# Filler matmuls on the tensor engine, in the opening modulation phase and around expert routing, to hold its clock up

A Trainium2 kernel in raw Bass, reviewed for correctness before it was run.

## The reference

~~~python
import jax, jax.numpy as jnp
from jax import lax
import numpy as np
D_MODEL = 1024
BATCH = 1
SEQ = 512
DEPTH = 2
HEAD_DIM = 64
BLOCK = 128
EPS = 1e-6
FOX_HEADS = 4
MLA_HEADS = 4
MLA_Q_RANK = 256
MLA_KV_RANK = 128
MLA_NOPE_DIM = 64
MLA_ROPE_DIM = 32
MLA_V_DIM = 64
ROPE_THETA = 10000.0
SWA_HEADS = 4
SWA_KV_HEADS = 2
WINDOW = 128
DSA_HEADS = 4
DSA_IDX_HEADS = 8
DSA_IDX_DIM = 32
DSA_TOPK_MAX = 256
N_ALIBI = SWA_HEADS + DSA_HEADS
N_EXPERTS = 16
N_GROUPS = 4
EXPERTS_PER_GROUP = N_EXPERTS // N_GROUPS
TOP_K_EXPERTS = 2
D_EXPERT = 256
IN_SIZES = (
    FOX_HEADS * HEAD_DIM, FOX_HEADS * HEAD_DIM, FOX_HEADS * HEAD_DIM, FOX_HEADS,
    MLA_Q_RANK, MLA_KV_RANK, MLA_ROPE_DIM,
    SWA_HEADS * HEAD_DIM, SWA_KV_HEADS * HEAD_DIM, SWA_KV_HEADS * HEAD_DIM,
    DSA_HEADS * HEAD_DIM, HEAD_DIM, HEAD_DIM,
    DSA_IDX_HEADS * DSA_IDX_DIM, DSA_IDX_DIM, DSA_IDX_HEADS,
)
N_IN = sum(IN_SIZES)
D_MIX = FOX_HEADS * HEAD_DIM + MLA_HEADS * MLA_V_DIM + SWA_HEADS * HEAD_DIM + DSA_HEADS * HEAD_DIM
kernel_name = 'hybrid_fox_mla_swa_dsa_moe_block'
def rmsnorm(x, g):
    xf = x.astype(jnp.float32)
    y = xf * lax.rsqrt(jnp.mean(xf * xf, axis=-1, keepdims=True) + EPS)
    return (y * g.astype(jnp.float32)).astype(x.dtype)
def rope(x, pos):
    half = x.shape[-1] // 2
    inv = ROPE_THETA ** (-jnp.arange(half, dtype=jnp.float32) / half)
    ang = pos.astype(jnp.float32)[:, None] * inv[None, :]
    cos = jnp.cos(ang)[None, :, None, :]
    sin = jnp.sin(ang)[None, :, None, :]
    x1 = x[..., :half].astype(jnp.float32)
    x2 = x[..., half:].astype(jnp.float32)
    return jnp.concatenate([x1 * cos - x2 * sin, x2 * cos + x1 * sin], axis=-1).astype(x.dtype)
def causal_block_attention(q, k, v, log_forget=None):
    B, S, H, Dq = q.shape
    nb = S // BLOCK
    scale = Dq ** -0.5
    key_pos = jnp.arange(S)
    cum = None if log_forget is None else jnp.cumsum(log_forget.astype(jnp.float32), axis=1).swapaxes(1, 2)
    def one_block(i):
        start = i * BLOCK
        q_pos = start + jnp.arange(BLOCK)
        qi = lax.dynamic_slice_in_dim(q, start, BLOCK, axis=1)
        s = jnp.einsum('bqhd,bkhd->bhqk', qi, k, preferred_element_type=jnp.float32) * scale
        if cum is not None:
            ci = lax.dynamic_slice_in_dim(cum, start, BLOCK, axis=2)
            s = s + ci[..., :, None] - cum[..., None, :]
        causal = key_pos[None, :] <= q_pos[:, None]
        s = jnp.where(causal[None, None], s, -jnp.inf)
        p = jax.nn.softmax(s, axis=-1)
        return jnp.einsum('bhqk,bkhd->bqhd', p.astype(v.dtype), v)
    out = lax.map(one_block, jnp.arange(nb))
    return out.swapaxes(0, 1).reshape(B, S, H * v.shape[-1])
def sliding_window_sink_attention(q, k, v, sinks, slopes):
    B, S, Hq, Dh = q.shape
    Hkv = k.shape[2]
    G = Hq // Hkv
    nb = S // BLOCK
    scale = Dh ** -0.5
    qb = q.reshape(B, nb, BLOCK, Hkv, G, Dh)
    kb = k.reshape(B, nb, BLOCK, Hkv, Dh)
    vb = v.reshape(B, nb, BLOCK, Hkv, Dh)
    pad = ((0, 0), (1, 0), (0, 0), (0, 0), (0, 0))
    k_band = jnp.concatenate([jnp.pad(kb, pad)[:, :-1], kb], axis=2)
    v_band = jnp.concatenate([jnp.pad(vb, pad)[:, :-1], vb], axis=2)
    s = jnp.einsum('bnqhgd,bnkhd->bnhgqk', qb, k_band, preferred_element_type=jnp.float32) * scale
    qi = jnp.arange(BLOCK)[:, None]
    kj = jnp.arange(2 * BLOCK)[None, :]
    dist = qi - kj + BLOCK
    key_pos = jnp.arange(nb)[:, None, None] * BLOCK - BLOCK + kj[None]
    valid = (dist >= 0)[None] & (dist < WINDOW)[None] & (key_pos >= 0)
    alibi = slopes.astype(jnp.float32).reshape(Hkv, G, 1, 1) * dist.astype(jnp.float32)
    s = s - alibi
    s = jnp.where(valid[None, :, None, None], s, -jnp.inf)
    sink_col = jnp.broadcast_to(sinks.astype(jnp.float32).reshape(1, 1, Hkv, G, 1, 1), s.shape[:-1] + (1,))
    p = jax.nn.softmax(jnp.concatenate([s, sink_col], axis=-1), axis=-1)[..., :-1]
    out = jnp.einsum('bnhgqk,bnkhd->bnqhgd', p.astype(v.dtype), v_band)
    return out.reshape(B, S, Hq * Dh)
def dsa_attention(q, k, v, q_idx, k_idx, w_idx, slopes):
    B, S, H, Dh = q.shape
    top_k = min(DSA_TOPK_MAX, S // 4)
    nb = S // BLOCK
    scale = Dh ** -0.5
    key_pos = jnp.arange(S)
    w_idx = w_idx.astype(jnp.float32) * (DSA_IDX_HEADS ** -0.5) * (DSA_IDX_DIM ** -0.5)
    gather = jax.vmap(lambda table, idx: table[idx])
    slopes = slopes.astype(jnp.float32)
    def one_block(i):
        start = i * BLOCK
        q_pos = start + jnp.arange(BLOCK)
        qi = lax.dynamic_slice_in_dim(q, start, BLOCK, axis=1)
        qii = lax.dynamic_slice_in_dim(q_idx, start, BLOCK, axis=1)
        wi = lax.dynamic_slice_in_dim(w_idx, start, BLOCK, axis=1)
        idx_logits = jnp.einsum('bqhe,bke->bqhk', qii, k_idx, preferred_element_type=jnp.float32)
        score = jnp.einsum('bqh,bqhk->bqk', wi, jax.nn.relu(idx_logits))
        causal = key_pos[None, :] <= q_pos[:, None]
        score = jnp.where(causal[None], score, -jnp.inf)
        _, sel = lax.top_k(score, top_k)
        k_sel = gather(k, sel)
        v_sel = gather(v, sel)
        logits = jnp.einsum('bqhd,bqkd->bhqk', qi, k_sel, preferred_element_type=jnp.float32) * scale
        dist = (q_pos[None, :, None] - sel).astype(jnp.float32)
        logits = logits - slopes[None, :, None, None] * dist[:, None]
        ok = (sel <= q_pos[None, :, None])[:, None]
        logits = jnp.where(ok, logits, -jnp.inf)
        p = jax.nn.softmax(logits, axis=-1)
        return jnp.einsum('bhqk,bqkd->bqhd', p.astype(v.dtype), v_sel)
    out = lax.map(one_block, jnp.arange(nb))
    return out.swapaxes(0, 1).reshape(B, S, H * Dh)
def hybrid_mixer(h, w_in, b_forget, g_q_mla, w_q_up, g_kv_mla, w_kv_up, sinks, w_out):
    B, S, _ = h.shape
    pos = jnp.arange(S)
    alibi = 2.0 ** (-jnp.arange(1, N_ALIBI + 1, dtype=jnp.float32) * (8.0 / N_ALIBI))
    proj = jnp.einsum('bsd,dn->bsn', h, w_in)
    split_points = np.cumsum(IN_SIZES)[:-1].tolist()
    (a_q, a_k, a_v, a_f, b_cq, b_ckv, b_kr, c_q, c_k, c_v,
     d_q, d_k, d_v, d_qi, d_ki, d_wi) = jnp.split(proj, split_points, axis=-1)
    log_f = jax.nn.log_sigmoid(a_f.astype(jnp.float32) + b_forget.astype(jnp.float32))
    out_a = causal_block_attention(a_q.reshape(B, S, FOX_HEADS, HEAD_DIM),
                                   a_k.reshape(B, S, FOX_HEADS, HEAD_DIM),
                                   a_v.reshape(B, S, FOX_HEADS, HEAD_DIM), log_f)
    q_full = jnp.einsum('bsr,rn->bsn', rmsnorm(b_cq, g_q_mla), w_q_up).reshape(B, S, MLA_HEADS, MLA_NOPE_DIM + MLA_ROPE_DIM)
    kv_full = jnp.einsum('bsr,rn->bsn', rmsnorm(b_ckv, g_kv_mla), w_kv_up).reshape(B, S, MLA_HEADS, MLA_NOPE_DIM + MLA_V_DIM)
    q_nope, q_rot = q_full[..., :MLA_NOPE_DIM], q_full[..., MLA_NOPE_DIM:]
    k_nope, v_mla = kv_full[..., :MLA_NOPE_DIM], kv_full[..., MLA_NOPE_DIM:]
    k_rot = jnp.broadcast_to(rope(b_kr[:, :, None, :], pos), (B, S, MLA_HEADS, MLA_ROPE_DIM))
    q_mla = jnp.concatenate([q_nope, rope(q_rot, pos)], axis=-1)
    k_mla = jnp.concatenate([k_nope, k_rot], axis=-1)
    out_b = causal_block_attention(q_mla, k_mla, v_mla)
    out_c = sliding_window_sink_attention(c_q.reshape(B, S, SWA_HEADS, HEAD_DIM),
                                          c_k.reshape(B, S, SWA_KV_HEADS, HEAD_DIM),
                                          c_v.reshape(B, S, SWA_KV_HEADS, HEAD_DIM),
                                          sinks, alibi[:SWA_HEADS])
    out_d = dsa_attention(d_q.reshape(B, S, DSA_HEADS, HEAD_DIM), d_k, d_v,
                          d_qi.reshape(B, S, DSA_IDX_HEADS, DSA_IDX_DIM), d_ki, d_wi,
                          alibi[SWA_HEADS:])
    merged = jnp.concatenate([out_a, out_b, out_c, out_d], axis=-1)
    return jnp.einsum('bsm,md->bsd', merged, w_out)
def grouped_moe(h, w_router, b_router, w_gate, w_up, w_down):
    B, S, D = h.shape
    t = h.reshape(B * S, D)
    scores = jax.nn.sigmoid(jnp.einsum('td,de->te', t, w_router, preferred_element_type=jnp.float32))
    biased = scores + b_router.astype(jnp.float32)
    grouped = biased.reshape(-1, N_GROUPS, EXPERTS_PER_GROUP)
    group_score = lax.top_k(grouped, 2)[0].sum(-1)
    best_group = jnp.argmax(group_score, axis=-1)
    in_group = jax.nn.one_hot(best_group, N_GROUPS, dtype=jnp.bool_)[:, :, None]
    masked = jnp.where(in_group, grouped, -jnp.inf).reshape(-1, N_EXPERTS)
    _, expert_idx = lax.top_k(masked, TOP_K_EXPERTS)
    w = jnp.take_along_axis(scores, expert_idx, axis=1)
    w = w / jnp.sum(w, axis=-1, keepdims=True)
    gates = jnp.sum(jax.nn.one_hot(expert_idx, N_EXPERTS, dtype=jnp.float32) * w[..., None], axis=1)
    out = jnp.zeros((t.shape[0], D), jnp.float32)
    for e in range(N_EXPERTS):
        hid = jax.nn.silu(t @ w_gate[e]) * (t @ w_up[e])
        out = out + gates[:, e:e + 1] * (hid @ w_down[e]).astype(jnp.float32)
    return out.astype(h.dtype).reshape(B, S, D)
def setup_inputs(seed: int = 0) -> dict:
    key = jax.random.key(seed)
    ks = jax.random.split(key, 24)
    f32 = jnp.float32
    nrm = lambda k, shape, s: jax.random.normal(k, shape, f32) * s
    D = D_MODEL
    return {
        'x': nrm(ks[0], (BATCH, SEQ, D), 1.0),
        'c': nrm(ks[1], (BATCH, D), 1.0),
        'w_ada': nrm(ks[2], (DEPTH, D, 6 * D), 0.5 * D ** -0.5),
        'b_ada': nrm(ks[3], (DEPTH, 6 * D), 0.02),
        'g_norm1': 1.0 + nrm(ks[4], (DEPTH, D), 0.02),
        'w_in': nrm(ks[5], (DEPTH, D, N_IN), D ** -0.5),
        'b_forget': 1.0 + nrm(ks[6], (DEPTH, FOX_HEADS), 0.1),
        'g_q_mla': 1.0 + nrm(ks[7], (DEPTH, MLA_Q_RANK), 0.02),
        'w_q_up': nrm(ks[8], (DEPTH, MLA_Q_RANK, MLA_HEADS * (MLA_NOPE_DIM + MLA_ROPE_DIM)), MLA_Q_RANK ** -0.5),
        'g_kv_mla': 1.0 + nrm(ks[9], (DEPTH, MLA_KV_RANK), 0.02),
        'w_kv_up': nrm(ks[10], (DEPTH, MLA_KV_RANK, MLA_HEADS * (MLA_NOPE_DIM + MLA_V_DIM)), MLA_KV_RANK ** -0.5),
        'sinks': nrm(ks[11], (DEPTH, SWA_HEADS), 0.5),
        'w_out': nrm(ks[12], (DEPTH, D_MIX, D), D_MIX ** -0.5),
        'g_norm2': 1.0 + nrm(ks[13], (DEPTH, D), 0.02),
        'w_router': nrm(ks[14], (D, N_EXPERTS), D ** -0.5),
        'b_router': nrm(ks[15], (N_EXPERTS,), 0.01),
        'w_gate': nrm(ks[16], (DEPTH, N_EXPERTS, D, D_EXPERT), D ** -0.5),
        'w_up': nrm(ks[17], (DEPTH, N_EXPERTS, D, D_EXPERT), D ** -0.5),
        'w_down': nrm(ks[18], (DEPTH, N_EXPERTS, D_EXPERT, D), D_EXPERT ** -0.5),
        'g_final': 1.0 + nrm(ks[19], (D,), 0.02),
    }
def reference(x, c, w_ada, b_ada, g_norm1, w_in, b_forget, g_q_mla, w_q_up, g_kv_mla, w_kv_up,
              sinks, w_out, g_norm2, w_router, b_router, w_gate, w_up, w_down, g_final):
    c_act = jax.nn.silu(c)
    for l in range(DEPTH):
        mod = jnp.einsum('bd,dn->bn', c_act, w_ada[l]) + b_ada[l]
        sh1, sc1, gt1, sh2, sc2, gt2 = jnp.split(mod[:, None, :], 6, axis=-1)
        h = rmsnorm(x, g_norm1[l]) * (1.0 + sc1) + sh1
        x = x + gt1 * hybrid_mixer(h, w_in[l], b_forget[l], g_q_mla[l], w_q_up[l], g_kv_mla[l],
                                   w_kv_up[l], sinks[l], w_out[l])
        h = rmsnorm(x, g_norm2[l]) * (1.0 + sc2) + sh2
        x = x + gt2 * grouped_moe(h, w_router, b_router, w_gate[l], w_up[l], w_down[l])
    return rmsnorm(x, g_final)
_drawn_inputs = setup_inputs
def setup_inputs(seed=0):
    import zlib
    import numpy as np
    out = dict(_drawn_inputs(seed))
    spreads = {}
    factors = {'g_norm1': 2.819,
     'b_forget': 3.225,
     'g_q_mla': 8.0,
     'g_kv_mla': 4.598,
     'g_final': 8.053,
     'sinks': 8.0}
    for name, (base, spread) in spreads.items():
        noise = np.random.default_rng([zlib.crc32(name.encode()), seed]).standard_normal(out[name].shape)
        drawn = base * np.exp(spread * noise) if base else spread * noise
        out[name] = __import__('jax').numpy.asarray(drawn.astype(out[name].dtype))
    for name, factor in factors.items():
        out[name] = (out[name] * factor).astype(out[name].dtype)
    return out
~~~

## The kernel before

This version passed the check below.

Parts that the change does not touch are left out, as marked.

~~~python
import concourse.bass as bass
from concourse import mybir
import math
import numpy as np
F32 = mybir.dt.float32
I32 = mybir.dt.int32
ALU = mybir.AluOpType
ACT = mybir.ActivationFunctionType
AX = mybir.AxisListType
P = 128
SEQ, D, DEPTH = 512, 1024, 2
TT = SEQ // P
KT = D // P
HD = 64
HEADS = 4
NE, NG, FE = 16, 4, 256
EPS = 1e-6
IDX_HEADS, IDX_DIM, TOPK = 8, 32, 128
NOPE, ROPE = 64, 32
QR, KVR = 256, 128
NEG = -1e30
TAKEN = -3e38
BIG = 3e38
SIZES = [256, 256, 256, 4, 256, 128, 32, 256, 128, 128, 256, 64, 64, 256, 32, 8]
NAMES = ["aq", "ak", "av", "af", "bcq", "bckv", "bkr", "cq", "ck", "cv", "dq", "dk", "dv", "dqi", "dki", "dwi"]
OFF = {n: int(sum(SIZES[:i])) for i, n in enumerate(NAMES)}
N_IN = sum(SIZES)
CHUNKS = [("index", 360), ("dq", 384), ("bcq", 384), ("aq", 384), ("ak2", 388), ("cq", 384), ("cv", 128)]
INDEX_PARTS = [(OFF["dqi"], 288), (OFF["bkr"], 32), (OFF["bkr"] + 16, 16), (OFF["bkr"], 16), (OFF["dwi"], 8)]
CHUNK_AT = [None, OFF["dq"], OFF["bcq"], OFF["aq"], OFF["aq"] + 384, OFF["cq"], OFF["cv"]]
SLOTS, SLOT = 2, 8 * 388
ADA_SLOT = 2 * D
ROUNDS = 3
ADA_SLOTS = 3
SLOT_OF = [b % 3 for b in range(14)] + [0, 1] + [b % 2 for b in range(KT)]
HALF = P // 2
FORCED, FIRST = 4, 2
SLOTS_OF = 5
STEPS = [("L", 0, (3, 4)), ("L", 1, (0, 1)), ("H", 4, (2,)), ("H", 5, (3,)), ("H", 6, (4,)), ("L", 2, (0, 1)), ("H", 7, (2,)),
         ("H", 8, (3,)), ("L", 3, (4, 0)), ("H", 9, (1,)), ("H", 10, (2,))]
LOOP_TILE, LOOP_SLOT = 11, 3
STATIC = len(STEPS)
TILES = STATIC + 1
LOOP_AT = STATIC - 1
LAST = STATIC - 1
LAST_TILE = STEPS[LAST][1]
OTHERS = 8
MAX_TILES = TILES + OTHERS
COLUMNS = MAX_TILES + 1
ON_PE = [(2, 1), (TT - 1, 0), (TT - 1, 1)]
BACK = [(0, 0), (1, 0), (0, 1), (1, 1), (2, 0), (2, 1), (3, 0), (3, 1)]
BACK_BANK = [[0, 1, 2, 6], [3, 4, 5, 7]]
SUMS = [(0, 0), (1, 0), (0, 1), (1, 1), (2, 0), (2, 1), (3, 0), (3, 1)]
LIGHT = [r for r, (kind, _, _) in enumerate(STEPS) if kind == "L"]
# ... lines 55 to 57 left out
USERS = {q: [(r, e) for r in range(STATIC) for e, at in experts_of(r) if at == q] for q in range(SLOTS_OF)}
# ... lines 59 to 63 left out
GROUPS = "ABCD"
UNITS = [(g, i, h) for g in GROUPS for i in range(TT) for h in range(HEADS)]
QUADS = [(g, i) for g in GROUPS for i in range(TT)]
# ... lines 67 to 116 left out
def constants():
    q = np.arange(P)[:, None]
    c = np.arange(SEQ)[None, :]
    causal = np.where(c - (SEQ - P) > q, NEG, 0.0)
    dist = q - np.arange(2 * P)[None, :] + P
    window = np.where((dist >= 0) & (dist < P), 0.0, NEG)
# ... lines 123 to 125 left out
    cos = np.tile(np.cos(ang), (8, 1))
    sin = np.tile(np.concatenate([-np.sin(ang), np.sin(ang)]), (4, 1))
# ... lines 128 to 131 left out
    route = np.concatenate([np.broadcast_to(np.arange(P), (P, P)), np.triu(np.ones((P, P)), 1),
                            np.tile(np.arange(TT)[None, :] * P + q + 1, (1, 2)),
# ... lines 134 to 138 left out
    f = lambda a: np.ascontiguousarray(a, dtype=np.float32)
    return {"k_causal": f(causal), "k_window": f(window), "k_cos": f(cos), "k_sin": f(sin),
            "k_rows": f(rows), "k_ident": f(np.eye(P)), "k_route": f(route), "k_zero": f(np.zeros((P, D)))}
def trunk(nc, x_in, c_in, w_ada, b_ada, g_norm1, w_in, b_forget, g_q_mla, w_q_up, g_kv_mla, w_kv_up, sinks,
          w_out, g_norm2, w_router, b_router, w_gate, w_up, w_down, g_final,
          k_causal, k_window, k_cos, k_sin, k_rows, k_ident, k_route, k_zero, out):
    def sb(name, *shape):
        return nc.alloc_sbuf_tensor(name, [P, *shape], F32)
# ... lines 147 to 151 left out
    shared = sb("shared", rest + sum(widths) * TT)
    def part(first, *shape):
        t = shared[:, first * SEQ:(first + math.prod(shape)) * SEQ]
        return t.rearrange("p (h n) -> p h n", n=SEQ) if shape else t
    hT = part(0, KT)
    qA, kA = part(8, 2), part(10, 2)
# ... lines 158 to 168 left out
    wk_n, wk_v = sb("wk_n", 256), sb("wk_v", 256)
    ident, ones, eights = sb("ident", P), sb("ones", P), sb("eights", P)
    causal = sb("causal", SEQ)
    selmask = sb("selmask", 9 * P)
    gtB = sb("gtB", D)
# ... lines 174 to 208 left out
    ints = nc.alloc_sbuf_tensor("ints", [P, 128], I32)
# ... lines 210 to 262 left out
    mod_rows = nc.dram_tensor("mod_rows", [3, D], F32, kind="Internal").ap()
    norm_rows2 = nc.dram_tensor("norm_rows2", [SEQ, D], F32, kind="Internal").ap()
    y_rows = nc.dram_tensor("y_rows", [MAX_TILES * P, D], F32, kind="Internal").ap()
    banks = [nc.alloc_psum_tensor(f"bank{n}", [P, 512], F32) for n in range(8)]
# ... lines 267 to 269 left out
    rows_landed, shares_ready = sem("rows_landed"), sem("shares_ready")
    c_landed, c_ready, first_bias_ready = sem("c_landed"), sem("c_ready"), sem("first_bias_ready")
    first_ada_landed, first_bada_landed = [sem(f"first_ada_landed{n}") for n in range(KT)], sem("first_bada_landed")
    x_landed, crep_ready = sem("x_landed"), sem("crep_ready")
# ... lines 274 to 327 left out
    RING = 6
# ... lines 329 to 345 left out
    def ada_slot(b):
        n = SLOT_OF[b]
        return wbuf[:, KT * D + n * ADA_SLOT:KT * D + (n + 1) * ADA_SLOT] if n < 2 else shared[:, rest:rest + ADA_SLOT]
    def first_slot(k):
        flat = lambda t: t.rearrange("p h n -> p (h n)")
        return [wbuf[:, KT * D:KT * D + ADA_SLOT], wbuf[:, KT * D + ADA_SLOT:KT * D + 2 * ADA_SLOT],
                early[0], early[1], flat(hT[:, 0:4, :]), flat(hT[:, 4:8, :]),
                wbuf[:, SLOT:SLOT + 2 * D], wbuf[:, SLOT + 2 * D:SLOT + 4 * D]][k]
    MOD_COL = [16, 32, 0]
# ... lines 355 to 364 left out
    CONSTS, SMALLS = 4, 18 + 2
# ... lines 366 to 386 left out
    with nc.Block() as block:
# ... lines 388 to 646 left out
        def _(dve):
# ... lines 648 to 659 left out
            def rank(dst, src, tmp):
                full = [P, src.shape[1], 4, 4]
                tmp = tmp.rearrange("p (g j) -> p g j", j=16).rearrange("p g (a b) -> p g a b", b=4)
                mine, other = src.unsqueeze(3).to_broadcast(full), src.unsqueeze(2).to_broadcast(full)
# ... lines 664 to 667 left out
            dve.wait_ge(x_landed, 2 * 16)
            nc.vector.tensor_reduce(collect[:, :], ident[:, :].rearrange("p (j a e) -> p a e j", j=4, a=2)[:, 0], AX.X, ALU.add)
            nc.vector.tensor_copy(crep, cact.unsqueeze(2).to_broadcast([P, KT, 32])).then_inc(crep_ready, 1)
            for i in range(TT):
# ... lines 672 to 692 left out
            dve.wait_ge(first_turned, 1)
            nc.vector.tensor_copy(biasT[:, 0:16], banks[7][:, 0:16]).then_inc(first_bias_ready, 1)
            dve.wait_ge(first_used, KT)
            nc.vector.tensor_copy(ada_row[:, :], banks[6][:, :]).then_inc(first_row_ready, 1)
            dve.wait_ge(first_bias_ready, 1)
            dve.wait_ge(first_rows_turned, 1)
            link(add_bias(0, banks[7][:, :], 0))
            dve.wait_ge(norm1_landed, 16)
            scale1()
            for l in range(DEPTH):
# ... lines 703 to 726 left out
                def top(i):
                    at, w = P * (i * (i + 1) // 2 - 1), P * (i + 1)
                    sc = score[:, 0:w]
                    link(nc.vector.tensor_tensor(sc[:, i * P:w], sc[:, i * P:w], causal[:, SEQ - P:SEQ], ALU.add))
                    for _ in range(TOPK // 8):
                        link(nc.vector.max(max8, sc))
# ... lines 733 to 773 left out
                def scores(u):
# ... lines 775 to 783 left out
                    else:
                        mask = causal[:, SEQ - n:SEQ]
                    scale = (NOPE + ROPE) ** -0.5 if g == "B" else HD ** -0.5
                    wait_filled(dve, ("S", u))
# ... lines 788 to 826 left out
                def diagonals(v):
                    for k in range(KT):
                        last = nc.vector.tensor_scalar(diag[:, k * P:(k + 1) * P], ident[:, :], v[:, k:k + 1],
                                                       None, ALU.mult)
                    last.then_inc(diag_ready, 1)
# ... lines 832 to 1007 left out
                def spread_plan():
# ... lines 1009 to 1014 left out
                    for n, (i, c) in enumerate(ON_PE):
                        last = nc.vector.tensor_scalar(gate_diag[:, n * P:(n + 1) * P], ident[:, :],
                                                       kept_gate[:, c * TT + i:c * TT + i + 1], None, ALU.mult)
                    last.then_inc(last_ready, 1)
# ... lines 1019 to 1033 left out
                    output(r % 2, 2 * r + 1)
                turns = turns_of(dve)
                with dve.Fori(0, turns) as j:
                    hidden(0, j + (LOOP_AT + 1))
                    turned(0, j * 2 + (2 * TILES + 2))
                    dve.wait_ge(y_stored[l][0], j * 16 + 16 * (LOOP_AT // 2))
                    dve.sem_inc(dve_passed, 1)
                    output(0, j * 2 + (2 * LOOP_AT + 1))
                need(dve, last_silu, 1)
                nc.vector.tensor_tensor(hid[1], banks[3][:, 256:512], sg[1], ALU.mult).then_inc(last_hidden, 1)
                dve.wait_ge(y_stored[l][1], 16 * (LOOP_AT // 2))
                for m in range(2):
                    need(dve, last_filled, m + 1)
                    nc.vector.tensor_tensor(ysb[1][:, m * 512:(m + 1) * 512], banks[6 + m][:, :],
                                            gtB[:, m * 512:(m + 1) * 512], ALU.mult).then_inc(last_y, 1)
                added = [0]
                def add_choices(i):
                    need(dve, choice_landed[i], 32)
                    for c in range(2):
                        if (i, c) not in ON_PE:
                            added[0] += 1
                            nc.vector.scalar_tensor_tensor(out=x[:, i, :], in0=choice[i][c],
                                                           scalar=kept_gate[:, c * TT + i:c * TT + i + 1],
                                                           in1=x[:, i, :], op0=ALU.mult, op1=ALU.add).then_inc(choices_added, 1)
                            need(dve, choices_added, added[0])
                def add_last(n, i, m):
                    need(dve, spread_back, BACK.index((i, m)) + 1)
                    xs = x[:, i, m * 512:(m + 1) * 512]
                    nc.vector.tensor_tensor(xs, banks[BACK_BANK[m][i]][:, :], xs, ALU.add).then_inc(combined, 1)
                def normed(i):
                    dve.wait_ge(root_ready, l * totals[root_ready] + TT + i + 1)
                    link(nc.vector.reciprocal(rstd[:, i:i + 1], rstd[:, i:i + 1]))
                    if l < DEPTH - 1:
                        nc.vector.tensor_scalar(norm_diag[:, i * P:(i + 1) * P], ident[:, :], rstd[:, i:i + 1], None, ALU.mult)\
                            .then_inc(xhat_ready, 1)
                    else:
                        dve.wait_ge(consts_landed, (CONSTS + 1) * 16)
                        nc.vector.scalar_tensor_tensor(out=tok[:, i, :], in0=x[:, i, :], scalar=rstd[:, i:i + 1],
                                                       in1=final_gain, op0=ALU.mult, op1=ALU.mult).then_inc(fin_rows, 1)
                add_choices(0)
                add_last(0, 0, 0)
                add_choices(1)
                for n in range(1, 4):
                    add_last(n, *SUMS[n])
                add_choices(2)
                for n in range(4, 6):
                    add_last(n, *SUMS[n])
                normed(0)
                normed(1)
                for n in range(6, 8):
                    add_last(n, *SUMS[n])
                normed(2)
                normed(3)
                if l < DEPTH - 1:
                    wait_drained(dve, ("mod", 2))
                    dve.wait_ge(norm1_landed, (l + 2) * 16)
                    scale1()
        @block.tensor
        def _(pe):
            def mm(dst, lhsT, rhs, first=True, last=True):
                return nc.tensor.matmul(dst, lhsT, rhs, start=first, stop=last)
            def features(name, rows, w, rhs, kt):
                wait_bank(pe, name)
                for k in range(kt):
                    last = mm(bank(name)[0:rows, :], w(k), rhs[:, k, :], k == 0, k == kt - 1)
                last.then_inc(psum_filled, 1)
            def project(name, n, at, rows):
                features(name, rows, lambda k: slot(n, CHUNKS[n][1])[:, k, at:at + rows], hT, KT)
            def turn(name, parts):
                wait_bank(pe, name)
                for dst, src, size in parts:
                    last = nc.tensor.transpose(dst, src, ident[0:size, 0:size])
                last.then_inc(psum_filled, 1)
            def turn_rows(name, k):
                turn(name, [(bank(name)[:, i * P:(i + 1) * P], tok[:, i, k * P:(k + 1) * P], P) for i in range(TT)])
            def norm_turn(k, i):
                return mm(bank(("h1", k))[:, i * P:(i + 1) * P], x[:, i, k * P:(k + 1) * P], norm_diag[:, i * P:(i + 1) * P])
            def sum_mods(r):
                need(pe, ada_used, KT * (r + 1))
                for n in range(4):
                    last = mm(banks[6 + r % 2][32 * n:32 * n + 32, :], ones[:, 0:32], ada_sum[r][:, n * 512:(n + 1) * 512])
                last.then_inc(sum_used, 1)
            def turn_mods(r):
                need(pe, row_ready, r + 1)
                turn(("mod", r), [(bank(("mod", r))[:, j * P:(j + 1) * P], ada_row[:, j * P:(j + 1) * P], P) for j in range(4)])
            now[0] = 0
            pe.wait_ge(crep_ready, 1)
            for k in range(KT):
                pe.wait_ge(first_ada_landed[k], 16)
                for n in range(4):
                    last = mm(banks[6][32 * n:32 * n + 32, :], crep[:, k, :], first_slot(k)[:, n * 512:(n + 1) * 512],
                              k == 0, k == KT - 1)
                last.then_inc(first_used, 1)
                if k == 2:
                    pe.wait_ge(x_landed, 2 * 16)
                    pe.wait_ge(first_bada_landed, 16)
                    nc.tensor.transpose(banks[7][:, 0:16], bada[0:16, :], ident[0:16, 0:16]).then_inc(first_turned, 1)
                    pe.wait_ge(first_rows, TT)
                    for m in range(RING):
                        turn_rows(("h1", m), m)
            pe.wait_ge(first_row_ready, 1)
            pe.wait_ge(first_bias_ready, 1)
            for j in range(4):
                last = nc.tensor.transpose(banks[7][:, j * P:(j + 1) * P], ada_row[:, j * P:(j + 1) * P], ident[:, :])
            last.then_inc(first_rows_turned, 1)
            pe.wait_ge(consts_set, 5)
            for l in range(DEPTH):
                now[0] = l
                if l == 0:
                    for k in range(RING, KT):
                        turn_rows(("h1", k), k)
                else:
                    for k in range(RING):
                        wait_bank(pe, ("h1", k))
                    for i in range(TT):
                        pe.wait_ge(xhat_ready, (l - 1) * TT + i + 1)
                        for k in range(RING):
                            last = norm_turn(k, i)
                            if i == TT - 1:
                                last.then_inc(psum_filled, 1)
                    for k in range(RING, KT):
                        wait_bank(pe, ("h1", k))
                        for i in range(TT):
                            last = norm_turn(k, i)
                        last.then_inc(psum_filled, 1)
                need(pe, win_landed[0], 16)
                wait_bank(pe, ("qi", 0))
                for k in range(KT):
                    wait_drained(pe, ("h1", k))
                    last = mm(bank(("qi", 0))[:, :], slot(0, CHUNKS[0][1])[:, k, 0:P], hT[:, k, :], k == 0, k == KT - 1)
                last.then_inc(psum_filled, 1)
                project(("qi", 1), 0, P, P)
                need(pe, narrow_landed, (len(INDEX_PARTS) - 1) * 16)
                project("kiwi", 0, 256, 104)
                need(pe, win_landed[1], 16)
                project(("qD", 0), 1, 0, P)
                wait_drained(pe, "kiwi")
                turn("wiT", [(bank("wiT")[:, i * 8:(i + 1) * 8], kiwiT[0:8, i * P:(i + 1) * P], 8) for i in range(TT)])
                def host(name, n, at, i, first):
                    for h in range(first, first + 4):
                        r = slice(32 * (h % 4), 32 * (h % 4) + 32)
                        wait_bank(pe, ("idx", i, h))
                        mm(bank(("idx", i, h))[:, 0:P * (i + 1)], qi[r, h // 4, i * P:(i + 1) * P], ki[r, 0:P * (i + 1)])\
                            .then_inc(psum_filled, 1)
                    project(name, n, at, P)
                host(("qD", 1), 1, P, 1, 0)
                host("kvD", 1, 256, 1, 4)
                need(pe, win_landed[2], 16)
                project(("cq", 0), 2, 0, P)
                wait_drained(pe, "kvD")
                turn("vDT", [(bank("vDT")[:, i * 64:(i + 1) * 64], vdT[0:64, i * P:(i + 1) * P], 64) for i in range(TT)])
                project(("cq", 1), 2, P, P)
                project("ckv", 2, 256, P)
                need(pe, small_landed, SMALLS * 16)
                turn("bias", [(bank("bias")[:, 0:48], bada[0:48, :], 48)])
                need(pe, win_landed[3], 16)
                host(("qA", 0), 3, 0, 2, 0)
                host(("qA", 1), 3, P, 2, 4)
                sum_mods(0)
                project(("kA", 0), 3, 256, P)
                need(pe, cq_squared, 3)
                wait_bank(pe, "ssq")
                for m in range(2):
                    last = mm(bank("ssq")[:, :], ones[:, :], sqT[:, m, :], m == 0, m == 1)
                last.then_inc(psum_filled, 1)
                wait_bank(pe, "ssk")
                mm(bank("ssk")[:, :], ones[:, :], sqT[:, 2, :]).then_inc(psum_filled, 1)
                need(pe, win_landed[4], 16)
                host(("kA", 1), 4, 0, 3, 0)
                for i in range(TT):
                    wait_bank(pe, ("vA", i))
                    for k in range(KT):
                        last = mm(bank(("vA", i))[:, 0:260], hT[:, k, i * P:(i + 1) * P], slot(4, 388)[:, k, 128:388],
                                  k == 0, k == KT - 1)
                    last.then_inc(psum_filled, 1)
                sum_mods(1)
                wait_drained(pe, ("vA", TT - 1))
                wait_bank(pe, "afT")
                for i in range(TT):
                    for h in range(HEADS):
                        last = mm(bank("afT")[32 * h:32 * h + 32, i * P:(i + 1) * P],
                                  vA[:, i, 256 + h:257 + h].to_broadcast([P, 32]), ident[:, :])
                last.then_inc(psum_filled, 1)
                turn_mods(0)
                need(pe, win_landed[5], 16)
                host(("qC", 0), 5, 0, 3, 4)
                project(("qC", 1), 5, P, P)
                project("kC", 5, 256, P)
                need(pe, win_landed[6], 16)
                wait_bank(pe, "vC")
                for i in range(TT):
                    for k in range(KT):
# ... lines 1226 to 1242 left out
                Q = {"A": qA, "B": qBn, "C": qC, "D": qD}
                K = {"A": lambda m: kA[:, m, :], "B": lambda m: kBn[:, m, :], "C": lambda m: kC[:, m, :], "D": lambda m: kD}
                V = {"A": lambda h, t: vA[:, t, h * HD:(h + 1) * HD], "B": lambda h, t: vB[:, t, h * HD:(h + 1) * HD],
# ... lines 1246 to 1270 left out
                def quad_values(q):
# ... lines 1272 to 1276 left out
                    for m in range(2):
                        for e in range(2):
                            last = mm(bank(("R", q))[HD * e:HD * (e + 1), m * P:(m + 1) * P],
                                      rsd[q % 2][:, 2 * m + e:2 * m + e + 1].to_broadcast([P, HD]), ident[:, :])
                    last.then_inc(psum_filled, 1)
                    if q >= 2:
                        need(pe, o_drained, q - 1)
                    for j in range(len(jobs_of)):
                        wait_drained(pe, ("T", q, j))
                    for m in range(2):
                        for t in range(n // P):
                            for e in range(2):
                                h = 2 * m + e
                                j, a = divmod(h, len(jobs_of[0]))
                                last = mm(to[HD * e:HD * (e + 1), m * P:(m + 1) * P], V[g](h, k0 // P + t),
                                          turned_of[q % 2 * 4 + j][:, a * n + t * P:a * n + (t + 1) * P], t == 0, t == n // P - 1)
                    last.then_inc(o_filled, 1)
                need(pe, forget_ready, 1)
                wait_drained(pe, ("vA", TT - 1))
                quad_scores(0)
                turn_mods(1)
                for q in range(len(QUADS)):
                    if q + 1 < len(QUADS):
                        if QUADS[q + 1] == ("B", 0):
                            need(pe, qrope_ready, 1)
                            need(pe, krope_ready, 2 + HEADS)
                            wait_drained(pe, ("vB", 1))
                        if QUADS[q + 1] == ("D", 0):
                            need(pe, rows_landed, 5 * 16)
                        quad_scores(q + 1)
                    quad_turn(q)
                    if q > 0:
                        quad_values(q - 1)
                quad_values(len(QUADS) - 1)
                def spread(name):
                    need(pe, diag_ready, 1)
                    for m in range(2):
                        wait_bank(pe, (name, m))
                        mm(bank((name, m))[:, :], ones[:, :], diag[:, m * 512:(m + 1) * 512]).then_inc(psum_filled, 1)
                def part_sums(name, w, moving):
                    wait_bank(pe, name)
                    for k in range(KT):
                        r = slice(32 * (k % 4), 32 * (k % 4) + 32)
                        last = mm(bank(name)[r, 0:P], w[:, k, :], moving(k), k < 4, k >= 4)
                    last.then_inc(parts_filled, 1)
                def collect_parts(name, n, at):
                    need(pe, parts_copied, n)
                    mm(bank(name)[:, P:P + NE], parts[at], collect[:, :]).then_inc(psum_filled, 1)
                def router_parts(i):
                    for half in range(2):
                        wait_drained(pe, ("h2", i, half))
                    part_sums(("router", i), wrs, lambda k: hT[:, k, i * P:(i + 1) * P])
                def router(i):
                    collect_parts(("router", i), i + 2, i)
                def turn_x(i, half):
                    need(pe, x_added, 2 * i + half + 1)
                    name = ("h2", i, half)
                    turn(name, [(bank(name)[:, k * P:(k + 1) * P], x[:, i, (4 * half + k) * P:(4 * half + k + 1) * P], P)
                                for k in range(4)])
                need(pe, wout_landed, 16)
                for i in range(TT):
                    need(pe, o_drained, len(QUADS) - TT + i + 1)
                    for m in range(2):
                        name = ("out", i, m)
                        wait_bank(pe, name)
                        for k in range(KT):
                            last = mm(bank(name)[:, :], hT[:, k, i * P:(i + 1) * P], wo[:, k, m * 512:(m + 1) * 512],
                                      k == 0, k == KT - 1)
                        last.then_inc(psum_filled, 1)
                        if m == 0 and i == 0:
                            part_sums("rbias", wr, lambda k: modT[:, 24 + k:25 + k].to_broadcast([P, P]))
                        if m == 0 and i > 1:
                            router(i - 2)
                        if m == 0 and i > 0:
                            turn_x(i - 1, 0)
                            turn_x(i - 1, 1)
                    if i == 0:
                        collect_parts("rbias", 1, TT)
                        need(pe, wrs_ready, 1)
                    else:
                        router_parts(i - 1)
                turn_x(TT - 1, 0)
                router(TT - 2)
                turn_x(TT - 1, 1)
                router_parts(TT - 1)
                router(TT - 1)
                spread("gt2")
                if l < DEPTH - 1:
                    sum_mods(2)
                need(pe, chosen, 1)
                wait_bank(pe, "pos")
                sel = rout[:, 7, :]
                mm(bank("pos")[:, 0:NE], before, sel[:, 0:NE])
                for j in range(TT):
                    last = mm(bank("pos")[:, (j + 1) * NE:(TT + 1) * NE].rearrange("p (i e) -> p i e", e=NE), ones[:, :],
                              sel[:, j * NE:(j + 1) * NE].unsqueeze(1).to_broadcast([P, TT - j, NE]), j == 0, j == TT - 1)
                    if j == 0:
                        mm(bank("pos")[:, NE:TT * NE], before, sel[:, NE:TT * NE], False, False)
                last.then_inc(psum_filled, 1)
                if l < DEPTH - 1:
                    turn_mods(2)
                need(pe, first_sel_ready, 1)
                for half in range(2):
                    for k in range(4):
                        at = (4 * half + k) * P
                        for i in range(TT):
                            last = mm(banks[6 + half][:, k * P:(k + 1) * P], tok[:, i, at:at + P], first_sel[:, i, :], i == 0, i == TT - 1)
                    last.then_inc(xt_filled[l], 1)
                need(pe, onehots_ready, 1)
                wait_bank(pe, "inv")
                wait_drained(pe, ("gt2", 1))
                for n in range(8):
                    last = mm(inverted[:, 0:COLUMNS], in_slot[:, n, :], in_tile[:, n, :], n == 0, n == 7)
                last.then_inc(psum_filled, 1)
                def turn_tile(s, landed, before_it):
                    pe.wait_ge(xg_landed[l][s], landed)
                    pe.sem_inc(pe_passed, 1)
                    for half, taken in ((0, xt_act[l]), (1, xt_dve[l])):
                        pe.wait_ge(taken, before_it)
                        for k in range(4):
                            last = nc.tensor.transpose(banks[half][:, k * P:(k + 1) * P],
                                                       xg[s][:, (4 * half + k) * P:(4 * half + k + 1) * P], ident[:, :])
                        last.then_inc(xt_filled[l], 1)
                def gate_up(s, q, turned, landed):
                    gu, d = expert(q)
                    pe.wait_ge(xt_act[l], turned)
                    pe.wait_ge(xt_dve[l], turned)
                    pe.wait_ge(gu_landed[l][q], landed)
                    for n in range(4):
                        for k in range(KT):
                            last = mm(banks[2 + s][:, n * P:(n + 1) * P], gu[:, n // 2, k, n % 2 * P:(n % 2 + 1) * P],
                                      xgT[s][:, k * P:(k + 1) * P], k == 0, k == KT - 1)
                    last.then_inc(gu_filled[l], 1)
                def gate_up_light(r, s, slots):
                    pe.wait_ge(xt_act[l], r + 1)
                    pe.wait_ge(xt_dve[l], r + 1)
                    for q in slots:
                        pe.wait_ge(gu_landed[l][q], 32 * nth_use(r, q))
                    for k in range(KT):
                        for g, q in enumerate(slots):
                            last = mm(banks[2 + s][HALF * g:HALF * (g + 1), :].rearrange("p (g f) -> p g f", g=2), xgT[s][:, k * P + HALF * g:k * P + HALF * (g + 1)],
                                      expert(q)[0][:, :, k, :], k == 0, k == KT - 1)
                    last.then_inc(gu_filled[l], 1)
                def down(s, q, ready, landed, taken):
                    d = expert(q)[1]
                    pe.wait_ge(hidden_ready[l], ready)
                    pe.wait_ge(d_landed[l][q], landed)
                    for m in range(2):
                        if taken is not None:
                            pe.wait_ge(y_taken[l], taken + m)
                        for f in range(2):
                            last = mm(banks[4 + 2 * s + m][:, :], hid[s][:, f * P:(f + 1) * P],
                                      d[:, f, m * 512:(m + 1) * 512], f == 0, f == 1)
                        last.then_inc(down_filled[l], 1)
                def turn_hidden(r, s):
                    pe.wait_ge(hidden_ready[l], r + 1)
                    for f in range(2):
                        last = nc.tensor.transpose(banks[2 + s][:, f * P:(f + 1) * P], hid[s][:, f * P:(f + 1) * P], ident[:, :])
                    last.then_inc(hidt_filled[l], 1)
                def down_light(r, s, slots, taken):
                    pe.wait_ge(hidt_ready[l], LIGHT.index(r) + 1)
                    for q in slots:
                        pe.wait_ge(d_landed[l][q], 16 * nth_use(r, q))
                    for m in range(2):
                        if taken is not None:
                            pe.wait_ge(y_taken[l], taken + m)
                        for f in range(2):
                            for g, q in enumerate(slots):
                                last = mm(banks[4 + 2 * s + m][HALF * g:HALF * (g + 1), :],
                                          hidt[:, f * P + HALF * g:f * P + HALF * (g + 1)],
                                          expert(q)[1][:, f, m * 512:(m + 1) * 512], f == 0, f == 1)
                        last.then_inc(down_filled[l], 1)
                def gate_up_step(r):
                    kind, tile, slots = STEPS[r]
                    if kind == "L":
                        gate_up_light(r, r % 2, slots)
                    else:
                        gate_up(r % 2, slots[0], r + 1, 32 * nth_use(r, slots[0]))
                def down_step(r):
                    kind, tile, slots = STEPS[r]
                    taken = 2 * (r - 2) + 1 if r >= 2 else None
                    if kind == "L":
                        down_light(r, r % 2, slots, taken)
                    else:
                        down(r % 2, slots[0], r + 1, 16 * nth_use(r, slots[0]), taken)
                gate_up_step(0)
                pe.wait_ge(act_drained, count_of[l]["act"])
# ... lines 1464 to 1519 left out
        def _(sp):
# ... lines 1521 to 1558 left out
            def load_first_ada(k):
                sp.dma_start(first_slot(k), w_ada[0:1].rearrange("a k n -> (a k) n")[k * P:(k + 1) * P, 0:2 * D])\
                    .then_inc(first_ada_landed[k], 16)
            sp.dma_start(x[:, :, :], x_in.rearrange("b (i p) d -> p (b i) d", p=P)).then_inc(x_landed, 16)
            sp.dma_start(ident[:, :], k_ident).then_inc(x_landed, 16)
            sp.dma_start(bada[0:16, :], flat_bias(0, 0, 16)).then_inc(first_bada_landed, 16)
            load_norm1(0)
# ... lines 1566 to 1568 left out
            def load_constants(late):
                for dst, src in [[(route[:, :], k_route), (causal[:, :], k_causal)],
                                 [(wr[:, :, 0:NE], w_router.rearrange("(k p) e -> p k e", p=P)),
                                  (brt, b_router.rearrange("(a e) -> a e", a=1).partition_broadcast(P))]][late]:
# ... lines 1573 to 1710 left out
_INS = ["x", "c", "w_ada", "b_ada", "g_norm1", "w_in", "b_forget", "g_q_mla", "w_q_up", "g_kv_mla", "w_kv_up",
        "sinks", "w_out", "g_norm2", "w_router", "b_router", "w_gate", "w_up", "w_down", "g_final"]
def kernel(**inputs):
# ... lines 1714 to 1719 left out
    for name, a in given.items():
        arrays[f"in_{name}"] = a
        args.append(nc.dram_tensor(f"in_{name}", a.shape, mybir.dt.from_np(a.dtype), kind="ExternalInput").ap())
    args.append(nc.dram_tensor("out_0", (1, SEQ, D), F32, kind="ExternalOutput").ap())
# ... lines 1724 to 1727 left out
~~~

## The change

The tensor engine idles while the first modulation weights stream in, and again while routing decisions are computed, so its clock falls back and the next real matmuls run slow. The change fills those gaps with matmuls of the identity against data already in SBUF, writing into PSUM banks 6 and 7 while those hold nothing live. The wait on `first_bias_ready` moves into the `k == 2` step, so that bank 7 is free before the fillers overwrite it. No filler result is read and no semaphore count changes.

~~~diff
--- before.py
+++ after.py
@@ -1115,8 +1115,10 @@
                 last.then_inc(sum_used, 1)
             def turn_mods(r):
                 need(pe, row_ready, r + 1)
                 turn(("mod", r), [(bank(("mod", r))[:, j * P:(j + 1) * P], ada_row[:, j * P:(j + 1) * P], P) for j in range(4)])
+            def keep_warm(moving):
+                mm(banks[7][:, 0:moving.shape[1]], ident[:, :], moving)
             now[0] = 0
             pe.wait_ge(crep_ready, 1)
             for k in range(KT):
                 pe.wait_ge(first_ada_landed[k], 16)
@@ -1130,14 +1132,20 @@
                     nc.tensor.transpose(banks[7][:, 0:16], bada[0:16, :], ident[0:16, 0:16]).then_inc(first_turned, 1)
                     pe.wait_ge(first_rows, TT)
                     for m in range(RING):
                         turn_rows(("h1", m), m)
+                    pe.wait_ge(first_bias_ready, 1)
+                if k > 2:
+                    keep_warm(first_slot(k)[:, 0:512])
+                if 2 < k < KT - 1:
+                    keep_warm(first_slot(k)[:, 512:768])
             pe.wait_ge(first_row_ready, 1)
-            pe.wait_ge(first_bias_ready, 1)
             for j in range(4):
                 last = nc.tensor.transpose(banks[7][:, j * P:(j + 1) * P], ada_row[:, j * P:(j + 1) * P], ident[:, :])
             last.then_inc(first_rows_turned, 1)
             pe.wait_ge(consts_set, 5)
+            for n in range(2):
+                mm(banks[6][:, :], ident[:, :], first_slot(KT - 1)[:, n * 512:(n + 1) * 512])
             for l in range(DEPTH):
                 now[0] = l
                 if l == 0:
                     for k in range(RING, KT):
@@ -1362,8 +1370,10 @@
                 router(TT - 1)
                 spread("gt2")
                 if l < DEPTH - 1:
                     sum_mods(2)
+                for n in range(3 if l < DEPTH - 1 else 4):
+                    keep_warm(causal[:, :])
                 need(pe, chosen, 1)
                 wait_bank(pe, "pos")
                 sel = rout[:, 7, :]
                 mm(bank("pos")[:, 0:NE], before, sel[:, 0:NE])
@@ -1374,8 +1384,9 @@
                         mm(bank("pos")[:, NE:TT * NE], before, sel[:, NE:TT * NE], False, False)
                 last.then_inc(psum_filled, 1)
                 if l < DEPTH - 1:
                     turn_mods(2)
+                keep_warm(causal[:, :])
                 need(pe, first_sel_ready, 1)
                 for half in range(2):
                     for k in range(4):
                         at = (4 * half + k) * P
~~~

## The check

The check is the build for the chip, then a run in the instruction-level simulator with its race detector on. The run must end, and the outputs must be finite and agree with the reference within bounds. The ways it can end:

A. it passes
B. a data race: two accesses to the same memory (SBUF, PSUM or DRAM) that nothing orders, a PSUM bank conflict among them
C. a semaphore race: a wait that different increments can meet, or an increment or clear that is not ordered with a wait and can change what the wait sees
D. deadlock or hang: instructions wait on each other for ever, whether the build finds the cycle, the simulator stops, or the run times out
E. NaN or inf turns up in an output or on the way
F. wrong values: finite, but they differ from the reference by more than the check allows
G. a read of memory that was never written or still holds another tile's data, or an access out of bounds
H. the build refuses the kernel: no space, an operand or instruction that the hardware rules do not allow, or a check of the builder such as low-precision accumulation
I. the chip stops the program with an error

## The review, before the run

**PSUM bank 7, opening loop.** The `bada` transpose writes `banks[7][:, 0:16]`. DVE copies it out and increments `first_bias_ready`. The wait on that semaphore now sits at the end of the `k == 2` block, and fillers run only for `k > 2`, so write-after-read is ordered. The later `ada_row` transposes into bank 7 follow on the same engine. Safe.

**Deadlock through the moved wait.** DVE needs `first_turned`, which PE increments earlier in the same block. The visible DVE code waits for `first_used` at `KT` only after the bias copy. Lines 672 to 692 are hidden, but they begin in the row loop that appears to supply `first_rows`. Low risk.

**PSUM bank 6, two trailing fillers.** DVE's copy of bank 6 increments `first_row_ready`, which PE waits for first. Bank 7 is being read by `add_bias` at that time, so bank 6 is the right choice. The next visible writer is `sum_mods(0)`, on PE, with start set. Safe.

**Bank 7 around routing.** `sum_mods(1)` used it, and `turn_mods(1)` has already waited for `row_ready`. If the attention output uses banks 6 and 7, `o_drained` reaches 16 before the last `out` tile. `sum_mods(2)` uses bank 6. The gather into `banks[6 + half]` comes later on PE, with start at `i == 0`. The Trainium skill's PSUM page says a starting matmul overwrites its outputs, so filler values do not leak.

**Operands and numerics.** `ident` is covered by `x_landed` at 32. `causal` has been used by DVE before PE gets there, so its load is ordered transitively. Its -1e30 entries times 0 or 1 stay finite. Widths of 512 and 256 fp32 fit one bank.

**Reads of `first_slot(k)` after release.** This is the doubtful place. The real matmuls end with `last.then_inc(first_used, 1)`, which announces that slot `k` has been consumed. The new `keep_warm(first_slot(k)[:, 0:512])`, and the 512:768 one, read that slot after the announcement and carry no increment. Anyone who waits for `first_used >= k + 1` may refill the slot while they read.

- Slots 4 and 5 lie in `hT`. Its drains need the modulation values, hence `first_rows_turned`, which PE raises after these fillers. Closed.
- Slot 3 is `early[1]`; its next writer is not shown.
- Slots 6 and 7 are `wbuf[SLOT:SLOT + 4 * D]`, columns 3104 to 7200. The weight ring has two slots of 3104 columns. If chunk n uses slot n % 2, as `SLOTS, SLOT = 2, 8 * 388` suggests, chunk 1 (`dq`, 8 × 384 = 3072) occupies 3104 to 6176. The slot 7 fillers read 5152 to 5664 in the loop. After `consts_set` they read 5152 to 6176 in the trailing pair. Every one of those columns lies inside the `dq` chunk.

The `dq` load must wait for the first modulation matmuls, and the natural gate is `first_used` at `KT`. The per-k increments suggest that intermediate counts release slots too. The diff touches no load. Under that gate the DMA write to 3104..6176 is unordered with the `k == 7` filler. It is also unordered with the trailing pair, which waits for `first_row_ready` and `consts_set` as well. Even a gate on `first_rows_turned` would leave the trailing pair exposed. A gate on a later PE increment, such as the `psum_filled` of `("h1", 6)`, closes it, and that would delay a load needed soon. The values read do not matter, but the race detector reports the unordered access.

The load code (lines 1573 to 1710) is not shown, so this is inference. Feeding the fillers from `x` would remove the question.

Least trusted: `first_slot(KT - 1)` read after `first_used` has reached 8.

A 36%, B 55%, C 2%, D 3%, E 1%, F 1%, G 1%, H 1%, I 0%

Forecast: B.

## The result

The version failed with a data race.

~~~text
RaceCondition: Single-core race (core 0)
WRITE(wbuf) without proper synchronization with prior op READ(wbuf) which is PE instruction #66, but this WRITE is only synchronized with PE instructions through #65. The current op is SDMA packets on HWDGE queue of SP (qSPDynamicHW) engines 0,1,2,3,4,5,6,7,8,9,10,11,12,13,14,15 (#21 on engine 0).
Prior Instruction I-3971 :  PE Matmult out=[dt.float32@bank7_set:[[512, 128], [1, 512]]] in=[dt.float32@wbuf_set+5152:[[12288, 128], [1, 512]], dt.float32@ident_set:[[128, 128], [1, 128]]] start_tensor_calc=True stop_tensor_calc=True tile_size=(128, 128) tile_position=(0, 0) 
Current Instruction I-8041 :  SP DMACopy wait:S[first_used]>=8 out=[dt.float32@wbuf_set+3104:[[12288, 128], [384, 8], [1, 384]]] in=[dt.float32@in_w_in_set+1700:[[2380, 128], [304640, 8], [1, 384]]] queue=qSPDynamicHW mode=Copy oob_is_err=True cce_op=AluOpType.bypass single_packet=False ant_dge_precooked=True  update:S[win_landed1]+=16
~~~

## The repair

A later version passed the same check. Against the failing version:

~~~diff
--- before.py
+++ after.py
@@ -1110,47 +1110,46 @@
                 return mm(bank(("h1", k))[:, i * P:(i + 1) * P], x[:, i, k * P:(k + 1) * P], norm_diag[:, i * P:(i + 1) * P])
             def sum_mods(r):
                 need(pe, ada_used, KT * (r + 1))
                 for n in range(4):
                     last = mm(banks[6 + r % 2][32 * n:32 * n + 32, :], ones[:, 0:32], ada_sum[r][:, n * 512:(n + 1) * 512])
                 last.then_inc(sum_used, 1)
             def turn_mods(r):
                 need(pe, row_ready, r + 1)
                 turn(("mod", r), [(bank(("mod", r))[:, j * P:(j + 1) * P], ada_row[:, j * P:(j + 1) * P], P) for j in range(4)])
-            def keep_warm(moving):
-                mm(banks[7][:, 0:moving.shape[1]], ident[:, :], moving)
+            def keep_warm(columns, to=banks[7]):
+                mm(to[:, 0:columns], ident[:, :], x[:, 0, 0:columns])
             now[0] = 0
             pe.wait_ge(crep_ready, 1)
             for k in range(KT):
                 pe.wait_ge(first_ada_landed[k], 16)
                 for n in range(4):
                     last = mm(banks[6][32 * n:32 * n + 32, :], crep[:, k, :], first_slot(k)[:, n * 512:(n + 1) * 512],
                               k == 0, k == KT - 1)
                 last.then_inc(first_used, 1)
                 if k == 2:
                     pe.wait_ge(x_landed, 2 * 16)
                     pe.wait_ge(first_bada_landed, 16)
                     nc.tensor.transpose(banks[7][:, 0:16], bada[0:16, :], ident[0:16, 0:16]).then_inc(first_turned, 1)
                     pe.wait_ge(first_rows, TT)
                     for m in range(RING):
                         turn_rows(("h1", m), m)
                     pe.wait_ge(first_bias_ready, 1)
-                if k > 2:
-                    keep_warm(first_slot(k)[:, 0:512])
-                if 2 < k < KT - 1:
-                    keep_warm(first_slot(k)[:, 512:768])
+                if k in (KT - 3, KT - 2):
+                    keep_warm(512)
+                if k > KT - 3:
+                    keep_warm(256)
             pe.wait_ge(first_row_ready, 1)
             for j in range(4):
                 last = nc.tensor.transpose(banks[7][:, j * P:(j + 1) * P], ada_row[:, j * P:(j + 1) * P], ident[:, :])
             last.then_inc(first_rows_turned, 1)
             pe.wait_ge(consts_set, 5)
-            for n in range(2):
-                mm(banks[6][:, :], ident[:, :], first_slot(KT - 1)[:, n * 512:(n + 1) * 512])
+            keep_warm(512, banks[6])
             for l in range(DEPTH):
                 now[0] = l
                 if l == 0:
                     for k in range(RING, KT):
                         turn_rows(("h1", k), k)
                 else:
                     for k in range(RING):
                         wait_bank(pe, ("h1", k))
                     for i in range(TT):
@@ -1366,32 +1365,32 @@
                 turn_x(TT - 1, 0)
                 router(TT - 2)
                 turn_x(TT - 1, 1)
                 router_parts(TT - 1)
                 router(TT - 1)
                 spread("gt2")
                 if l < DEPTH - 1:
                     sum_mods(2)
                 for n in range(3 if l < DEPTH - 1 else 4):
-                    keep_warm(causal[:, :])
+                    keep_warm(512)
                 need(pe, chosen, 1)
                 wait_bank(pe, "pos")
                 sel = rout[:, 7, :]
                 mm(bank("pos")[:, 0:NE], before, sel[:, 0:NE])
                 for j in range(TT):
                     last = mm(bank("pos")[:, (j + 1) * NE:(TT + 1) * NE].rearrange("p (i e) -> p i e", e=NE), ones[:, :],
                               sel[:, j * NE:(j + 1) * NE].unsqueeze(1).to_broadcast([P, TT - j, NE]), j == 0, j == TT - 1)
                     if j == 0:
                         mm(bank("pos")[:, NE:TT * NE], before, sel[:, NE:TT * NE], False, False)
                 last.then_inc(psum_filled, 1)
                 if l < DEPTH - 1:
                     turn_mods(2)
-                keep_warm(causal[:, :])
+                keep_warm(512)
                 need(pe, first_sel_ready, 1)
                 for half in range(2):
                     for k in range(4):
                         at = (4 * half + k) * P
                         for i in range(TT):
                             last = mm(banks[6 + half][:, k * P:(k + 1) * P], tok[:, i, at:at + P], first_sel[:, i, :], i == 0, i == TT - 1)
                     last.then_inc(xt_filled[l], 1)
                 need(pe, onehots_ready, 1)
                 wait_bank(pe, "inv")
~~~

## Which parts matter

Each of these was run through the same check:

- the repair without its part at lines 1146 to 1147 (from `for n in range(2):`) of the failing version: failed with a data race ("RaceCondition: Single-core race (core 0) / READ(wbuf) without proper synchronization with prior op WRITE(wbuf) that updates win_landed1 to 16, but this READ only waited on win_landed1 >= 0. The prior op is SDMA packets on HWDGE queue of SP (qSPDynamicHW) engines 0,1,2,3,4,5,6,7,8,9,10,11,12,13,14,15 (#21 on engine 0). / Prior Instruction I-8036 :  SP DMACopy wait:S[first_used]>=8 out=[dt.float32@wbuf_set+3104:[[12288, 128], [384, 8], [1, 384]]] in=[dt.float32@in_w_in_set+1700:[[2380, 128], [304640, 8], [1, 384]]] queue=qSPDynamicHW mode=Copy oob_is_err=T")

## Why

**The fault.** In the opening loop, the fourth matmul of each trip carries `last.then_inc(first_used, 1)`. That increment tells every waiter that PE has finished with slot `k`. The change then adds `keep_warm(first_slot(k)[:, 0:512])` after it, which reads the same slot again and increments nothing. At `k == 7` this is a read after the last release.

**The overlap.** `first_slot(7)` starts at `SLOT + 2 * D` = 3104 + 2048 = 5152. The filler therefore reads wbuf columns 5152 to 5663. The DMA in the message loads weight chunk 1 at `wbuf_set+3104`, 8 × 384 = 3072 columns, up to 6175. All 512 columns read lie inside the range written.

**The message, counted.** These PE instructions precede that filler:

- 8 trips × 4 matmuls = 32.
- In the `k == 2` block, 1 `bada` transpose and 6 × 4 turned row blocks = 25.
- For `k` = 3 to 6, two fillers each = 8.

That makes 65, and the 65th is the matmul that raises `first_used` to 8. The DMA has `wait:S[first_used]>=8`, so it is "only synchronized with PE instructions through #65". The filler is #66. Its `bank7` output, offset 5152 and width 512 also fit no other filler. The fillers of slot 6 overlap the DMA too, at 3104 to 3871, but they come before #65 and are covered.

**The second place.** The pair after `pe.wait_ge(consts_set, 5)` reads `first_slot(KT - 1)[:, n * 512:(n + 1) * 512]`, columns 5152 to 6175. It is later still in PE order, and nothing orders it with the same DMA. The run of the repair without that part shows it: the in-loop fillers already read `x`, yet the check still reports a race. There the accesses appear in the other order, a READ of wbuf that "only waited on win_landed1 >= 0" after the DMA's WRITE. The printed text stops before naming the reading instruction. The pair fits, since its columns lie in that DMA's range.

**What cures it.** Two edits are needed:

- `keep_warm` now takes its moving operand from `x[:, 0, 0:columns]`. This removes the `k == 7` read named in the message. `x` is covered by `pe.wait_ge(x_landed, 2 * 16)` in the `k == 2` block, and no weight load that is shown writes it.
- The trailing pair becomes `keep_warm(512, banks[6])`. The run above shows this part to be necessary.

With both in place, the increment of `first_used` again follows PE's last read of each slot. This is a cure and not a silencing: the unordered access no longer exists.

**What has nothing to do with it.** The retimed fillers (which `k`, 512 or 256 columns) and the drop from two trailing matmuls to one do not bear on this race. The `causal` operand around routing was not accused either; it changes to `x` with the helper's new signature. The moved `first_bias_ready` wait stays as it was.

**Not settled.** Restoring only the in-loop reads was not run; that the `k == 7` read races by itself rests on the first message. The failing run stopped at its first race, so it does not show whether the filler on slot 3 (`early[1]`), the fillers in `hT`, or the `causal` reads would have drawn a later report. Keeping all slot reads and raising the eighth `first_used` only from the last of them is no remedy by the code: the trailing pair stands after `pe.wait_ge(first_row_ready, 1)`, and DVE raises `first_row_ready` only after `dve.wait_ge(first_used, KT)`, so PE and DVE would wait on each other; not run.

## On a chip

Probably only the checker objects: a filler may read a mix of old and new weights, but its product goes into bank 7, which the `ada_row` transposes overwrite, or into bank 6, whose next visible writer is `sum_mods(0)` with start set, and the DMA's own data is not changed by being read. This rests on the code, and on the Trainium skill's SBUF page, which says engine and DMA ports cannot contend; no chip run is shown.

## The review in hindsight

The review was right in letter and in place. The deciding step was to ask what `last.then_inc(first_used, 1)` promises to others, and to notice that the new matmuls read the slot "after the announcement and carry no increment". It then mapped slot 7 onto the weight ring and got the `dq` chunk at 3104 to 6176. It named both the `k == 7` filler and the trailing pair, and guessed the gate `first_used` at `KT`. The message confirms the gate and the filler, and the run of parts confirms that the pair had to go too.

It also proposed feeding the fillers from `x`, which is what the repair does.

One small gap: it put slot 6 in the same doubtful range without saying why its fillers are safe. They precede the eighth increment in PE order, so a wait for 8 covers them.

## What to carry to other kernels

When instructions are added that read a buffer only to keep an engine busy, find the increment that releases that buffer and check that every new read comes before it in the engine's order. A discarded result does not exempt the read: the race detector can report an unordered overlap with the next DMA into those bytes. Compute the column ranges of all aliases of the buffer, since the next writer may address it under another name and shape. The safer operand for such work is a tensor that has already landed and that nothing writes while the reads may still be in flight.
